# A change to a kernel

A Trainium2 kernel in raw Bass. Each change is traced through the code before it is run; then its result is given, and at the end why.

## The inputs

From the reference program:

~~~python
D_MODEL = 1024
BATCH = 1
SEQ = 256
DEPTH = 2
DEC_BATCH = 8
DEC_SEQ = 4
PAST_LEN = 2048
PAGE_SIZE = 128
W_A = D_MODEL // 2
CONV_A = 3
W_B = D_MODEL // 2
POOL_WINDOWS = (2, 4, 8, 16)
N_POOL_GROUPS = len(POOL_WINDOWS)
POOL_GROUP = W_B // N_POOL_GROUPS
POOL_BUF = max(POOL_WINDOWS) - 1
W_C = D_MODEL
LRU_HEADS = 8
LRU_HEAD_DIM = W_C // LRU_HEADS
CONV_C = 4
LRU_C = 8.0
W_D = D_MODEL // 2
CONV_D = 31
N_BRANCH = 4
IN_A = 3 * W_A
IN_B = W_B
IN_C = 2 * W_C
IN_D = 2 * W_D
IN_G = N_BRANCH * D_MODEL
OFF_B = IN_A
OFF_C = OFF_B + IN_B
OFF_D = OFF_C + IN_C
OFF_G = OFF_D + IN_D
IN_TOTAL = OFF_G + IN_G
PEER_HEADS = 8
N_KEYS = 128
N_EXPERTS = N_KEYS * N_KEYS
KEY_DIM = 128
PEER_TOPK = 16
PEER_BLOCK = 256
EPS = 1e-6
kernel_name = 'hybrid_conv_pool_rglru_conformer_peer_step'
~~~

The reference program's inputs, by name, type and shape:

~~~text
x_prompt: float32 [1, 256, 1024]
x_sample: float32 [8, 4, 1024]
state_conv_a: float32 [2, 8, 2, 512]
state_pool: float32 [2, 8, 15, 512]
state_conv_c: float32 [2, 8, 3, 1024]
state_lru_h: float32 [2, 8, 1024]
state_conv_d: float32 [2, 8, 30, 512]
norm1_g: float32 [2, 1024]
w_in: float32 [2, 1024, 9216]
b_gate: float32 [2, 4096]
conv_a_w: float32 [2, 3, 512]
pool_w: float32 [2, 4, 128, 128]
pool_scale: float32 [2, 512]
conv_c_w: float32 [2, 4, 1024]
conv_c_b: float32 [2, 1024]
lru_wa: float32 [2, 8, 128, 128]
lru_ba: float32 [2, 1024]
lru_wi: float32 [2, 8, 128, 128]
lru_bi: float32 [2, 1024]
lru_lambda: float32 [2, 1024]
conv_d_w: float32 [2, 31, 512]
conv_d_b: float32 [2, 512]
ln_d_g: float32 [2, 512]
ln_d_b: float32 [2, 512]
w_pa: float32 [2, 512, 1024]
w_pb: float32 [2, 512, 1024]
w_pc: float32 [2, 1024, 1024]
w_pd: float32 [2, 512, 1024]
w_out: float32 [2, 1024, 1024]
norm2_g: float32 [2, 1024]
peer_wq: float32 [2, 1024, 2048]
peer_keys: float32 [2, 8, 2, 128, 128]
peer_u: float32 [2, 16384, 1024]
peer_v: float32 [2, 16384, 1024]
final_g: float32 [1024]
~~~

## The kernel

This version passes the check below. Parts that the changes do not touch are left out, as marked.

~~~python
from contextlib import ExitStack
import concourse.bass as bass
from concourse import mybir
F32 = mybir.dt.float32
F32R = mybir.dt.float32r
U32 = mybir.dt.uint32
ALU = mybir.AluOpType
ACT = mybir.ActivationFunctionType
AX = mybir.AxisListType
P = 128
DM = 1024
KC = DM // P
TP, NB, TS = 256, 8, 4
T = TP + NB * TS
DEPTH = 2
EPS = 1e-6
RING = 4
W_A = W_B = W_D = DM // 2
CA = W_A // P
CC = DM // P
CONV = {"a": 3, "c": 4, "d": 31}
POOL_BUF = 15
PAD = {"a": 2, "b": POOL_BUF, "c": 3, "d": 30}
CHUNKS = {"a": CA, "b": CA, "c": CC, "d": CA}
LRU_C = 8.0
HEADS, TOPK, NKEYS = 8, 16, 128
HK = HEADS * TOPK
HC = HEADS * 2
TILES = 3
# ... lines 30 to 38 left out
PCOL = {}
_n = 0
for _name, _w in PARAMS:
    PCOL[_name] = _n
    _n += _w
NPAR = _n
SECTIONS = [("B", 1, (8, 8, 8, 8)), ("C", 4, (8, 8, 8, 8)), ("S", 1, (4, 8, 4, 4)), ("D", 2, (8, 8, 8, 8)),
# ... lines 46 to 50 left out
GROUPS = {name: groups for name, groups, _ in SECTIONS}
# ... lines 52 to 78 left out
class Steps:
    def __init__(self, eng, sem):
        self.eng, self.sem, self.n, self.var = eng, sem, 0, 0
    def did(self, ins):
        ins.then_inc(self.sem, 1)
        self.n += 1
    def settle(self):
        self.eng.wait_ge(self.sem, self.n + self.var)
    def restart(self):
        self.eng.wait_ge(self.sem, self.n)
        self.eng.sem_clear(self.sem)
        self.n = 0
    def loop(self, count, body, per):
        before = self.n
        with self.eng.Fori(0, count) as i:
            self.var = i * per
            body(i)
            assert self.n == before + per, (self.n - before, per)
        self.var = 0
        self.n = before + per * count
def build(nc, w_first, x_in, params_in, final_in, pool_first, ext_in, h0_in, w_in, w_pool, w_lru, w_ab, w_c, w_d, w_out,
          w_q, w_keys, w_u, w_v, x_keep, y_out, ext_out, h_out):
    with ExitStack() as ctx:
        def sem(name):
            return ctx.enter_context(nc.semaphore(name))
        words = 57040
        start = (nc.sbuf_base + 31) // 32 * 32
        ctx.enter_context(nc.sbuf_tensor("arena", [P, words], F32))
# ... lines 107 to 127 left out
        par = keep("par", [NPAR])
# ... lines 129 to 134 left out
        iota16 = keep("iota16", [TOPK])
        iota_tiles = keep("iota_tiles", [P])
        routed = place("routed", NKEYS * T, [TILES, 3, HK])
# ... lines 138 to 157 left out
        d_val, d_gate, cd = over("d_val", "d_val", CA), over("d_gate", "d_gate", CA), over("cd", "cd", CA)
        ua = over("ua", "ua", 3 * CA)
        xconv, yg, rg, ig, aa = (over(n, n, CC) for n in ("xconv", "yg", "rg", "ig", "aa"))
        p_b, y_a = over("p_b", "p_b", CA), over("y_a", "y_a", CA)
        y_b = over("y_b", "p_b", CA)
        wins = [place(f"win{i}", offs["d_gate"] + i * 512, [row("b")])[:, :] for i in range(2)]
        prod_flat = place("prod_flat", offs["prod"], [4 * T])[:, :]
        yb_flat = place("yb_flat", offs["yb_high"], [CA * T])[:, :]
# ... lines 166 to 169 left out
        pair = {"p_b": (over("pb_high", "prod", CA, F32R), over("pb_low", "y_a", CA, F32R)),
# ... lines 171 to 178 left out
        h_last = place("h_last", o_stat + 2 * T, [CC, 1 + NB])
        h0 = place("h0", o_stat + 2 * T + 72, [CC, NB])
        h0a = place("h0a", o_stat + 2 * T + 136, [CC, NB])
        lru = place("lru", o_stat + 2 * T + 200, [8, CC])
# ... lines 183 to 189 left out
        eq = place("eq", o_r + 6144, [HK * TOPK])[:, :]
# ... lines 191 to 198 left out
        posf = place("posf", o_r + 11520, [2, HK])
# ... lines 200 to 203 left out
        bank = [ctx.enter_context(nc.psum_tensor(f"bank{i}", [P, 512], F32)) for i in range(8)]
        first_in, rest_in, par_in = sem("first_in"), sem("rest_in"), sem("par_in")
        x_here = sem("x_here")
        setup_loaded, setup_made = sem("setup_loaded"), sem("setup_made")
        landed = [sem(f"landed{s}") for s in range(RING)]
        gates_free, lru_a = sem("gates_free"), sem("lru_a")
        high_done, low_done = sem("high_done"), sem("low_done")
        half_done = sem("half_done")
        evacuated = sem("evacuated")
        x_raw, x_high, x_saved, x_loaded = (sem(n) for n in ("x_raw", "x_high", "x_saved", "x_loaded"))
        q_low_out = sem("q_low_out")
        q_high_out, c_high_out, c_low_out = (sem(n) for n in ("q_high_out", "c_high_out", "c_low_out"))
        ext_loaded, padded = sem("ext_loaded"), sem("padded")
        squared, sums, rooted, normed = (sem(n) for n in ("squared", "sums", "rooted", "normed"))
        softplus_exp, softplus_arg, softplus_done = sem("softplus_exp"), sem("softplus_arg"), sem("softplus_done")
        d_conv, ln_sum1, ln_centred, ln_squared, ln_sum2, ln_scaled, silu_done = (
# ... lines 220 to 225 stand in the diff
            sem(n) for n in ("scores_done", "scores_out", "selected", "weighed", "gated"))
        turned, turned_out, onehots, spread, spread_out = (
            sem(n) for n in ("turned", "turned_out", "onehots", "spread", "spread_out"))
        odd_onehots, spread_kept, during_gated, tile_gated = (
            sem(n) for n in ("odd_onehots", "spread_kept", "during_gated", "tile_gated"))
        next_high, next_low = sem("next_high"), sem("next_low")
        stored, v_step, route_step = sem("stored"), sem("v_step"), sem("route_step")
        first_sem, last_sem = landed[0], route_step
        def pcol(name, c, n=1):
            return par[:, PCOL[name] + c:PCOL[name] + c + n]
# ... lines 236 to 245 left out
        def by_seq(v):
            return v[:, TP:T].rearrange("p (b t) -> p b t", b=NB)
        def by_seq_all(v):
            return v[:, :, TP:T].rearrange("p c (b t) -> p c b t", b=NB)
        def norm_square(act, c):
            nc.scalar.activation(sq[:, c, :], x[:, c, :], ACT.Square).then_inc(squared, 1)
# ... lines 252 to 263 left out
        def norm_scale(dve, n, gain, split=True):
            for k in range(KC + 1):
                if k < KC:
                    nc.vector.scalar_tensor_tensor(xnf[:, k, :], x[:, k, :], gain[:, k:k + 1], stat[:, 0, :],
                                                   ALU.mult, ALU.mult).then_inc(x_raw, 1)
# ... lines 269 to 282 left out
        def next_low_parts(pool):
            for s in range(2):
                for half in range(2):
                    slot = 2 * s + half
                    pool.wait_ge(next_high, slot + 1)
                    nc.gpsimd.tensor_tensor(w_low[slot][:, :, :], raw[s][:, 4 * half:4 * half + 4, :],
                                            w_high[slot][:, :, :].bitcast(F32), ALU.subtract).then_inc(next_low, 1)
            pool.wait_ge(next_low, 4)
        with nc.Block() as block:
            @block.sync
            def _(sp):
                sp.dma_start(x[:, :, :], x_in.rearrange("p (k t) -> p k t", k=KC)).then_inc(x_here, 16)
                sp.dma_start(par[:, :], params_in[0]).then_inc(par_in, 16)
# ... lines 296 to 339 left out
        with nc.Fori(0, DEPTH) as layer:
            with nc.Block() as block:
                @block.sync
                def _(sp):
# ... lines 344 to 350 left out
                    for s in range(RING):
                        nc.sync.sem_inc(landed[s], 16)
# ... lines 353 to 356 left out
                    sp.dma_start(h0[:, :, :], h0_in[layer]).then_inc(ext_loaded, 16)
# ... lines 358 to 400 left out
                    sp.dma_start(par[:, :], params_in[layer + 1]).then_inc(par_in, 16)
# ... lines 402 to 405 left out
                def _(pool):
# ... lines 407 to 424 left out
                    nc.gpsimd.sem_inc(low_done, 4)
# ... lines 426 to 465 left out
                def _(pe):
                    res = [bank[s][:, 0:T] for s in range(8)]
                    def product(out, high, low, moving, start, stop):
# ... lines 469 to 509 left out
                            tile("C", g, s, res[s], "x")
                    n = 0
                    for s, src in enumerate(("p_b", "xconv", "xconv", "xconv")):
# ... lines 513 to 516 left out
                        for k0, wh, wl, count in halves("S", 0, s):
                            k0 += 4 * (s == 3)
                            for k in range(4):
                                if s > 0 and k % 2 == 0:
                                    pe.wait_ge(c_conv, (k0 + k) // 2 + 1)
                                if n >= 4:
                                    pe.wait_ge(extra_out, n - 3)
# ... lines 524 to 532 left out
                            tile("A", g, s, res[s], "x")
                    def branch_pairs(name, src, g):
                        turn = BRANCHES[name][1]
                        for s in range(0, RING, 2):
                            pe.wait_ge(evacuated, 2 * g + (EVAC[name] + s // 2 - 1))
                            tile(name, g, s, res[s], "x", evac=False)
                            pe.wait_ge(y_ready, turn + 1)
                            pe.wait_ge(gates_free, 2 * g + (KC * turn + s // 2 + 1))
                            tile(name, g, s + 1, res[5 + s], src, evac=False)
                    def branch(name, src):
                        with pe.Fori(0, GROUPS[name]) as g:
                            branch_pairs(name, src, g)
                    def ln_sum(of, signal):
# ... lines 546 to 552 stand in the diff
                    pe.wait_ge(d_conv, 1)
                    ln_sum(cd, ln_sum1)
                    with pe.Fori(1, 3) as g:
                        branch_pairs("XA", "a", g)
                    pe.wait_ge(ln_squared, 1)
                    ln_sum(d_gate, ln_sum2)
                    branch_pairs("XA", "a", 3)
# ... lines 560 to 566 left out
                    pe.wait_ge(y_ready, 3 + CA)
# ... lines 568 to 590 left out
                    for s in range(RING):
                        for _, wh, wl, count in halves("KEYS", 0, s):
                            for tt in range(TILES):
# ... lines 594 to 601 left out
                                last.then_inc(*((scores_done, 1) if tt < TILES - 1 else (half_done, count)))
# ... lines 603 to 684 left out
                def _(act):
                    A = nc.scalar.activation
                    def split(grp, s, width=8):
                        act.wait_ge(landed[s], 16 * grp + 16)
                        for half in range(width // 4):
                            act.wait_ge(half_done, 8 * grp + (2 * s + half - 3))
                            A(w_high[2 * (s % 2) + half][:, :, :], raw[s][:, 4 * half:4 * half + 4, :], ACT.Copy)\
                                .then_inc(high_done, 2 if width == 4 else 1)
                    def ahead(name, g, s, following=(8, 8)):
                        if s < 2:
                            split(group(name, g), s + 2, WIDTH[name][s + 2])
                        else:
                            split(group(name, g) + 1, s - 2, following[s - 2])
                    def step(name, g, s, out, func=ACT.Copy, following=(8, 8), signal=evacuated, **kw):
                        ahead(name, g, s, following)
                        act.wait_ge(half_done, 2 * number(name, g, s) + 2)
                        A(out, bank[s][:, 0:T], func, **kw).then_inc(signal, 1)
                    nc.scalar.sem_inc(high_done, 4)
                    norm_high(act, 0)
                    act.wait_ge(ext_loaded, 16 * 5)
                    def into_ext(m, name, g, s, c):
                        ahead(name, g, s)
                        act.wait_ge(half_done, 2 * number(name, g, s) + 2)
                        A(prompt_of(ext[m], m, c), bank[s][:, 0:TP], ACT.Copy)
# ... lines 709 to 720 stand in the diff
                                 following=(8, 8) if g == 0 else WIDTH["S"][:2])
                    n = 0
                    for s in range(RING):
                        for half in range(WIDTH["S"][s] // 4):
                            for k in range(4):
                                if k < 3:
                                    act.wait_ge(extra_done, n - n // 4 + 1)
                                else:
                                    act.wait_ge(half_done, 2 * number("S", 0, s) + (half + 1 if WIDTH["S"][s] == 8 else 2))
                                src = bank[4 + n % 4][:, 0:T]
                                c = 4 * half + k + 4 * (s == 3)
                                if s == 0:
                                    ins = A(y_b[:, c, :], src, ACT.Identity, scale=pcol("pool_scale", c))
# ... lines 734 to 741 stand in the diff
                    act.wait_ge(extra_out, 20)
# ... lines 743 to 766 stand in the diff
                            act.wait_ge(gates_free, c + (KC * (turn - 1) + 3))
                        step(name, g, s, gates[:, c, :], ACT.Sigmoid, following=following,
                             bias=par[:, bass.ds(c + (PCOL["b_gate"] + KC * number_of), 1)])
                    def branch_group(name, g, following=None):
                        following = following or WIDTH[name][:2]
                        for s in range(0, RING, 2):
                            gate_of(name, g, s, 2 * g + s // 2, following)
                            ahead(name, g, s + 1, following)
                    for name, after in (("XB", "XC"), ("XC", "XA")):
                        with act.Fori(0, GROUPS[name] - 1) as g:
                            branch_group(name, g)
                        branch_group(name, GROUPS[name] - 1, WIDTH[after][:2])
# ... lines 779 to 781 left out
                    A(d_gate, cd, ACT.Square).then_inc(ln_squared, 1)
                    branch_group("XA", 2)
                    branch_group("XA", 3, WIDTH["DG"][:2])
                    act.wait_ge(y_ready, 3)
                    for m in "bcda":
                        act.dma_start(ext_out[m][layer], ext[m][:, :, TP:TP + tail(m)]).then_inc(stored, 16)
                    act.dma_start(h_out[layer], h_last[:, :, :]).then_inc(stored, 16)
# ... lines 789 to 793 left out
                    for s in range(RING):
                        gate_of("DG", 1, s, 4 + s, WIDTH["DP"][:2])
                        if s == 0:
                            act.wait_ge(ln_scaled, 1)
                            for c in range(CA):
                                if c > 1:
                                    act.wait_ge(y_ready, 3 + c - 1)
                                A(bank[4 + 2 * (c % 2)][:, 0:T], cd[:, c, :], ACT.Silu, bias=pcol("ln_b", c),
                                  scale=pcol("ln_g", c)).then_inc(silu_done, 1)
                    def merged_high(c):
                        act.wait_ge(chunk_summed, c + 1)
                        A(m_high[:, c, :], bank[4 + c % RING][:, 0:T], ACT.Copy).then_inc(chunk_high, 1)
# ... lines 806 to 836 left out
                    A(routed[:, :, 2, :], routed[:, :, 2, :], ACT.Exp).then_inc(weighed, 1)
# ... lines 838 to 845 left out
                    for m in range(DURING):
# ... lines 847 to 849 left out
                        for half in range(2):
# ... lines 851 to 853 left out
                            if half == 1:
                                A(acts[:, BEFORE + m, :], bank[s][:, 0:T], ACT.Gelu_apprx_tanh).then_inc(evacuated, 1)
# ... lines 856 to 865 left out
                    def c_split(i, slot):
                        A(c_high[:, slot, :], acts[:, i, :], ACT.Copy).then_inc(c_high_out, 1)
# ... lines 868 to 915 left out
                def _(dve):
                    V = nc.vector
                    steps = Steps(dve, v_step)
                    did, settle = steps.did, steps.settle
                    def conv_tap(m, sums, out, bias):
                        e, n = ext[m], CHUNKS[m]
                        col = PCOL["conv_" + m]
                        def tap(j, last=False):
                            for c in range(n):
                                w = par[:, bass.ds(j * n + (col + c), 1)]
                                pr = e[:, c, bass.ds(j, TP)]
                                if isinstance(j, int) and j == 0:
                                    b = pcol(bias, c) if bias else 0.0
                                    did(V.tensor_scalar(sums[c], pr, w, b, ALU.mult, ALU.add))
                                else:
# ... lines 931 to 960 stand in the diff
                    def split(src, name, signal=None):
                        high, low = pair[name]
                        did(V.tensor_copy(high, src))
                        settle()
                        last = V.tensor_tensor(low, src, high.bitcast(F32), ALU.subtract)
                        if signal is None:
                            did(last)
                        else:
                            last.then_inc(signal, 1)
# ... lines 970 to 975 stand in the diff
                    for c in range(CA):
                        src, dst, valid = ext["b"][:, c, :], wins[0], 0
                        for level in range(c + 1):
                            d = 1 << level
                            valid += d
                            did(V.tensor_tensor(dst[:, valid:row("b")], src[:, valid:row("b")],
                                                src[:, valid - d:row("b") - d], ALU.add))
                            settle()
                            src, dst = dst, wins[1] if dst is wins[0] else wins[0]
                        w = 2 << c
                        a = PAD["b"]
                        win = src[:, a + TP:row("b")].rearrange("p (b w) -> p b w", b=NB)[:, :, a:a + TS]
                        did(V.scalar_tensor_tensor(p_b[:, c, 16:TP], src[:, a + 16:a + TP], 1.0 / w,
                                                   ext["b"][:, c, a + 16:a + TP], ALU.mult, ALU.subtract))
                        did(V.scalar_tensor_tensor(by_seq(p_b[:, c, :]), win, 1.0 / w, samples_of(ext["b"], "b", c),
                                                   ALU.mult, ALU.subtract))
                        did(V.tensor_tensor(p_b[:, c, 0:16], src[:, a:a + 16], first_cnt[:, c, :], ALU.mult))
                        settle()
# ... lines 994 to 1009 stand in the diff
                            did(V.tensor_copy(xc_high[:, c:c + 2, :], xconv[:, c:c + 2, :]))
                        if c > 0:
# ... lines 1012 to 1076 stand in the diff
                        c = 2 * g + s // 2
                        dve.wait_ge(half_done, 2 * number(name, g, s) + 2)
                        dve.wait_ge(evacuated, 2 * g + (EVAC[name] + s // 2 + 1))
                        out = acc[:, c, :] if turn == 0 else bank[s][:, 0:T]
                        V.tensor_tensor(out, bank[4 + s][:, 0:T], gates[:, c, :], ALU.mult).then_inc(gates_free, 1)
                        for j in taps:
                            settle()
                            d_tap(j, isinstance(j, int) and j == CONV["d"] - 1)
                        if turn > 0:
                            dve.wait_ge(gates_free, c + (KC * turn + 3))
                            did(V.tensor_tensor(acc[:, c, :], acc[:, c, :], bank[s][:, 0:T], ALU.add))
                            if not taps:
                                settle()
                    dve.wait_ge(evacuated, EVAC["A"] + 12)
                    a_sums = [bank[1 + c // 2 * 2][:, c % 2 * TP:(c % 2 + 1) * TP] for c in range(CA)]
                    a_tap = conv_tap("a", a_sums, y_a, None)
                    gb, gc, xv = ua[:, 0:CA, :], ua[:, CA:2 * CA, :], ua[:, 2 * CA:3 * CA, :]
                    def a_part(c):
                        if c == 0:
                            did(V.tensor_tensor(prompt_of(ext["a"], "a"), gc[:, :, 0:TP], xv[:, :, 0:TP], ALU.mult))
# ... lines 1097 to 1103 stand in the diff
                        elif c == 5:
                            for i in range(2):
                                did(V.tensor_tensor(y_a[:, 2 * i:2 * i + 2, 0:TP],
                                                    bank[1 + 2 * i][:, :].rearrange("p (c t) -> p c t", c=2),
                                                    gb[:, 2 * i:2 * i + 2, 0:TP], ALU.mult))
                            did(V.tensor_tensor(by_seq_all(y_a), by_seq_all(y_a), by_seq_all(gb), ALU.mult))
# ... lines 1110 to 1126 stand in the diff
                        for s in (1, 3):
                            merge("XA", g, s, [])
                    for s in (1, 3):
                        merge("XA", 0, s, [])
                    dve.wait_ge(ln_sum1, 1)
                    V.scalar_tensor_tensor(cd, bank[4][:, 0:T].unsqueeze(1).to_broadcast([P, CA, T]), -1.0 / W_D, cd, ALU.mult, ALU.add)\
                     .then_inc(ln_centred, 1)
                    before = steps.n
                    with dve.Fori(1, GROUPS["XA"]) as g:
                        steps.var = g * 2 - 2
# ... lines 1137 to 1140 left out
                    V.sem_inc(merges_done, 1)
# ... lines 1142 to 1147 left out
                    for c in range(CA):
# ... lines 1149 to 1152 left out
                        V.tensor_tensor(d_low[:, c, :], silu, d_high[:, c, :].bitcast(F32), ALU.subtract)\
                         .then_inc(y_ready, 1)
                    m_high, m_low = pair["merged"]
                    dve.wait_ge(evacuated, EVAC["DG"] + KC)
                    for c in range(KC + 1):
# ... lines 1158 to 1161 left out
                        if c > 0:
                            dve.wait_ge(chunk_high, c)
                            V.tensor_tensor(m_low[:, c - 1, :], bank[4 + (c - 1) % RING][:, 0:T],
                                            m_high[:, c - 1, :].bitcast(F32), ALU.subtract).then_inc(chunk_merged, 1)
                        if c < KC:
                            settle()
                            V.tensor_tensor(b, b, acc[:, c, :], ALU.add).then_inc(chunk_summed, 1)
                    for g in range(2):
                        for s in range(RING):
                            dve.wait_ge(half_done, 2 * number("OUT", g, s) + 2)
                            c = 4 * g + s
                            V.tensor_tensor(x[:, c, :], x[:, c, :], bank[s][:, 0:T], ALU.add).then_inc(evacuated, 1)
# ... lines 1174 to 1179 left out
                    with dve.Fori(0, 4) as g:
                        for s in range(RING):
                            dve.wait_ge(q_high_out, RING * g + (s + 1))
                            c = 4 * g + s
                            V.tensor_tensor(q_low[:, c, 0:T], bank[s][:, 0:T], q_high[:, c, 0:T].bitcast(F32),
                                            ALU.subtract).then_inc(q_low_out, 1)
                    n = 0
                    for s in range(RING):
                        for tt in range(TILES):
                            if tt < TILES - 1:
                                dve.wait_ge(scores_done, 2 * s + tt + 1)
# ... lines 1191 to 1197 left out
                    did_r, settle_r = routing.did, routing.settle
# ... lines 1199 to 1214 left out
                    def route(tt):
# ... lines 1216 to 1222 left out
                        first = v4[:, :, 0, :].unsqueeze(3).to_broadcast([P, HEADS, TOPK, TOPK])
                        second = v4[:, :, 1, :].unsqueeze(2).to_broadcast([P, HEADS, TOPK, TOPK])
                        did_r(V.tensor_tensor(cand.rearrange("p h (a b) -> p h a b", a=TOPK), first, second, ALU.add))
                        settle_r()
                        for q in range(HEADS // 4):
                            top16(lambda r: cand[:, 4 * q + r, :], lambda r: best[:, 4 * q + r, :],
                                  lambda r: pos[:, 4 * q + r, :])
                        pf = pos[:, :, :].rearrange("p h k -> p (h k)")
                        did_r(V.tensor_scalar(posab[:, 0, :], pf, 4, None, ALU.logical_shift_right))
                        did_r(V.tensor_scalar(posab[:, 1, :], pf, 15, None, ALU.bitwise_and))
                        settle_r()
# ... lines 1234 to 1254 stand in the diff
                    w3 = routed[:, :, 2, :].rearrange("p t (h k) -> p t h k", h=HEADS)
                    d3 = denom[:, :].rearrange("p (t h) -> p t h", t=TILES)
                    did(V.tensor_reduce(d3, w3, AX.X, ALU.add))
                    settle()
                    did(V.reciprocal(denom[:, :], denom[:, :]))
                    settle()
                    V.tensor_tensor(w3, w3, d3.unsqueeze(3).to_broadcast([P, TILES, HEADS, TOPK]), ALU.mult)\
                     .then_inc(gated, 1)
                    dve.wait_ge(turned, 1)
                    for j in range(3):
                        last = V.tensor_copy(selT[:, j, :], bank[4 + j][:, 0:T])
# ... lines 1266 to 1281 left out
                    def weigh(k):
                        a = acts[:, 0:BEFORE, 4 * k:4 * k + 4]
                        V.tensor_tensor(a, a, bank[4 + k % 2][:, :].rearrange("p (t i) -> p i t", t=4)[:, 0:BEFORE, :],
                                        ALU.mult).then_inc(spread_out, 1)
# ... lines 1286 to 1325 left out
                    def result(c):
                        V.tensor_tensor(x[:, c, :], x_back[:, c, :], bank[c][:, 0:T], ALU.add).then_inc(x_ready, 1)
                    for t in range(RING * GROUPS["VC"]):
                        for slot in range(RING):
                            low_activations(4 * t + NKEYS + slot, 4 * t + slot, slot)
                        if t + 1 in VC_SQUARES:
                            if t + 1 == VC_SQUARES[0]:
                                dve.wait_ge(half_done, 2 * number("VB", GROUPS["VB"] - 1, 3) + 2)
# ... lines 1334 to 1430 left out
~~~

## The check

Each version is built for the chip and then run in the instruction-level simulator with its race detector on. The run must end, and the outputs must be finite and agree with the reference within bounds. A version can fail by a data race, a semaphore race, a deadlock, NaN or inf, wrong values, a read of memory that it has not written, or a refusal by the build. The simulator fills memory that was never written with NaN and refuses most reads of bytes that still belong to an earlier tile.

## Change 1, to the kernel above

~~~diff
--- before.py
+++ after.py
@@ -220,6 +220,7 @@
             sem(n) for n in ("d_conv", "ln_sum1", "ln_centred", "ln_squared", "ln_sum2", "ln_scaled", "silu_done"))
         pooled, extra_done, extra_out, c_conv = (sem(n) for n in ("pooled", "extra_done", "extra_out", "c_conv"))
         lru_exp, lru_ratio, lru_root, y_ready = (sem(n) for n in ("lru_exp", "lru_ratio", "lru_root", "y_ready"))
+        ig_ready, scanned = sem("ig_ready"), sem("scanned")
         merges_done, chunk_summed, chunk_high = (sem(n) for n in ("merges_done", "chunk_summed", "chunk_high"))
         chunk_merged, x_ready = sem("chunk_merged"), sem("x_ready")
         scores_done, scores_out, selected, weighed, gated = (
@@ -546,7 +547,7 @@
                         for k in range(CA):
                             last = nc.tensor.matmul(res[4], ones[:, :], of[:, k, :], start=(k == 0), stop=(k == CA - 1))
                         last.then_inc(signal, 1)
-                    pe.wait_ge(extra_out, 20)
+                    pe.wait_ge(y_ready, 2)
                     branch("XB", "b")
                     branch("XC", "c")
                     branch_pairs("XA", "a", 0)
@@ -709,12 +710,12 @@
                         A(samples_of(ext[m], m, c), by_seq(bank[s][:, 0:T]), ACT.Copy).then_inc(evacuated, 1)
                     for s in range(RING):
                         into_ext("b", "B", 0, s, s)
-                    for g in range(2):
-                        for s in range(RING):
-                            into_ext("c", "C", g, s, 4 * g + s)
-                        if g == 0:
+                        if s == 0:
                             act.wait_ge(softplus_arg, 1)
                             A(lru[:, 1, :], lru[:, 0, :], ACT.Exp, scale=-1.0).then_inc(softplus_exp, 1)
+                    for g in range(2):
+                        for s in range(RING):
+                            into_ext("c", "C", g, s, 4 * g + s)
                     for g in range(2):
                         for s in range(RING):
                             step("C", 2 + g, s, yg[:, 4 * g + s, :], ACT.Gelu_apprx_tanh,
@@ -734,8 +735,8 @@
                                 elif s == 1:
                                     ins = A(rg[:, c, :], src, ACT.Sigmoid, bias=pcol("ba", c))
                                 else:
-                                    ins = A(ig[:, c, :], src, ACT.Sigmoid, bias=pcol("bi", c))
-                                ins.then_inc(extra_out, 1)
+                                    ins = A(src, src, ACT.Sigmoid, bias=pcol("bi", c))
+                                ins.then_inc(extra_out if s < 2 else ig_ready, 1)
                                 n += 1
                         ahead("S", 0, s)
                     act.wait_ge(softplus_done, 1)
@@ -743,24 +744,28 @@
                     def tanh_of(c0):
                         for c in (c0, c0 + 1):
                             act.wait_ge(lru_a, c + 1)
-                            last = A(rg[:, c, :], rg[:, c, :], ACT.Tanh, scale=lru[:, 7, c:c + 1])
-                        return last
+                            if c > 1:
+                                act.wait_ge(lru_ratio, c - 1)
+                            A(bank[5 + c % 2 * 2][:, 0:T], aa[:, c, :], ACT.Square)
+                            A(rg[:, c, :], rg[:, c, :], ACT.Tanh, scale=lru[:, 7, c:c + 1]).then_inc(lru_exp, 1)
                     for s in range(RING):
                         step("D", 0, s, d_val[:, s, :])
                         for c in (2 * s, 2 * s + 1):
                             A(aa[:, c, :], rg[:, c, :], ACT.Exp, scale=lru[:, 6, c:c + 1]).then_inc(lru_a, 1)
                         if s > 0:
-                            last = tanh_of(2 * s - 2)
-                    last = tanh_of(CC - 2)
-                    last.then_inc(lru_exp, 1)
+                            tanh_of(2 * s - 2)
+                    tanh_of(CC - 2)
                     for s in range(RING):
                         step("D", 1, s, d_gate[:, s, :], ACT.Sigmoid)
                     for g in range(3):
                         for s in range(RING):
                             step("A", g, s, ua[:, 4 * g + s, :], following=WIDTH["XB"][:2] if g == 2 else (8, 8))
-                            if (g, s) == (0, 3):
-                                act.wait_ge(lru_ratio, 1)
-                                A(rg, rg, ACT.Sqrt).then_inc(lru_root, 1)
+                            c = 4 * g + s
+                            if c < CC:
+                                act.wait_ge(lru_ratio, c + 1)
+                                if c > 1:
+                                    act.wait_ge(scanned, c - 1)
+                                A(bank[5 + c % 2 * 2][:, 0:T], rg[:, c, :], ACT.Sqrt).then_inc(lru_root, 1)
                     def gate_of(name, g, s, c, following=(8, 8)):
                         number_of, turn = BRANCHES[name]
                         if turn > 0:
@@ -931,30 +936,30 @@
                                     did(V.scalar_tensor_tensor(out[:, c, 0:TP] if last else sums[c], pr, w, sums[c],
                                                                ALU.mult, ALU.add))
                         return tap
-                    def conv_samples(m, out, bias, scratch, spot):
+                    def sample_weights(m, bias, spot):
+                        n, taps = CHUNKS[m], CONV[m]
+                        col = PCOL["conv_" + m]
+                        did(V.tensor_copy(spot[:, 0:taps * n], par[:, col:col + taps * n]))
+                        if bias:
+                            did(V.tensor_copy(spot[:, taps * n:taps * n + n], pcol(bias, 0, n)))
+                        settle()
+                    def conv_samples(m, out, bias, scratch, spot, t0, t1):
                         n, taps = CHUNKS[m], CONV[m]
                         e = ext[m][:, :, PAD[m] + TP:row(m)].rearrange("p c (b w) -> p c b w", b=NB)
-                        col = PCOL["conv_" + m]
                         w, b = spot[:, 0:taps * n], spot[:, taps * n:taps * n + n]
-                        did(V.tensor_copy(w, par[:, col:col + taps * n]))
-                        if bias:
-                            did(V.tensor_copy(b, pcol(bias, 0, n)))
-                        settle()
                         w = w.rearrange("p (j c) -> p c j", c=n).unsqueeze(2).to_broadcast([P, n, NB, taps])
                         size = n * NB * taps
-                        sets = max(1, min(TS, 1152 // size))
-                        product = [scratch[:, i * size:(i + 1) * size].rearrange("p (c b j) -> p c b j", c=n, b=NB)
-                                   for i in range(sets)]
+                        product = {t: scratch[:, (t - t0) * size:(t - t0 + 1) * size]
+                                   .rearrange("p (c b j) -> p c b j", c=n, b=NB) for t in range(t0, t1)}
                         s_out = by_seq_all(out)
-                        for t0 in range(0, TS, sets):
-                            for t in range(t0, t0 + sets):
-                                did(V.tensor_tensor(product[t - t0], e[:, :, :, t:t + taps], w, ALU.mult))
-                            settle()
-                            for t in range(t0, t0 + sets):
-                                did(V.tensor_reduce(s_out[:, :, :, t], product[t - t0], AX.X, ALU.add))
-                            settle()
+                        for t in range(t0, t1):
+                            did(V.tensor_tensor(product[t], e[:, :, :, t:t + taps], w, ALU.mult))
+                        settle()
+                        for t in range(t0, t1):
+                            did(V.tensor_reduce(s_out[:, :, :, t], product[t], AX.X, ALU.add))
+                        settle()
                         if bias:
-                            for t in range(TS):
+                            for t in range(t0, t1):
                                 did(V.tensor_tensor(s_out[:, :, :, t], s_out[:, :, :, t],
                                                     b.unsqueeze(2).to_broadcast([P, n, NB]), ALU.add))
                             settle()
@@ -970,6 +975,32 @@
                     V.sem_inc(gates_free, 2)
                     dve.wait_ge(par_in, 16 * layer + 16)
                     norm_scale(dve, 0, par[:, PCOL["norm1"]:PCOL["norm1"] + KC])
+                    did(V.tensor_scalar(lru[:, 0, :], pcol("lam", 0, CC), -1.0, None, ALU.mult))
+                    settle()
+                    V.tensor_tensor(lru[:, 0, :], lru[:, 0, :], pcol("lam", 0, CC), ALU.max).then_inc(softplus_arg, 1)
+                    dve.wait_ge(softplus_exp, 1)
+                    did(V.tensor_scalar(lru[:, 2, :], lru[:, 1, :], 2.0, None, ALU.add))
+                    settle()
+                    did(V.reciprocal(lru[:, 2, :], lru[:, 2, :]))
+                    settle()
+                    did(V.tensor_tensor(lru[:, 3, :], lru[:, 1, :], lru[:, 2, :], ALU.mult))
+                    settle()
+                    did(V.tensor_tensor(lru[:, 4, :], lru[:, 3, :], lru[:, 3, :], ALU.mult))
+                    settle()
+                    did(V.tensor_scalar(lru[:, 5, :], lru[:, 4, :], 2.0 / 17, 2.0 / 15, ALU.mult, ALU.add))
+                    for k in (13, 11, 9, 7, 5, 3, 1):
+                        settle()
+                        did(V.tensor_tensor(lru[:, 5, :], lru[:, 5, :], lru[:, 4, :], ALU.mult))
+                        settle()
+                        did(V.tensor_scalar(lru[:, 5, :], lru[:, 5, :], 2.0 / k, None, ALU.add))
+                    settle()
+                    did(V.tensor_tensor(lru[:, 5, :], lru[:, 5, :], lru[:, 3, :], ALU.mult))
+                    did(V.tensor_scalar(lru[:, 2, :], pcol("lam", 0, CC), -1.0, 0.0, ALU.mult, ALU.max))
+                    settle()
+                    did(V.tensor_tensor(lru[:, 5, :], lru[:, 5, :], lru[:, 2, :], ALU.add))
+                    settle()
+                    V.tensor_scalar(lru[:, 6, :], lru[:, 5, :], -LRU_C, None, ALU.mult)
+                    V.tensor_scalar(lru[:, 7, :], lru[:, 5, :], LRU_C, None, ALU.mult).then_inc(softplus_done, 1)
                     dve.wait_ge(padded, 1)
                     dve.wait_ge(ext_loaded, 16 * 5)
                     dve.wait_ge(evacuated, EVAC["B"] + 4)
@@ -994,16 +1025,14 @@
                         did(V.tensor_tensor(p_b[:, c, 0:16], p_b[:, c, 0:16], ext["b"][:, c, a:a + 16], ALU.subtract))
                     settle()
                     split(p_b, "p_b", pooled)
-                    did(V.tensor_scalar(lru[:, 0, :], pcol("lam", 0, CC), -1.0, None, ALU.mult))
-                    settle()
-                    V.tensor_tensor(lru[:, 0, :], lru[:, 0, :], pcol("lam", 0, CC), ALU.max).then_inc(softplus_arg, 1)
                     dve.wait_ge(evacuated, EVAC["C"] + 8)
                     c_tap = conv_tap("c", [bank[4 + c // 2][:, c % 2 * TP:(c % 2 + 1) * TP] for c in range(CC)], xconv,
                                      "conv_c_b")
                     for j in range(CONV["c"]):
                         c_tap(j, j == CONV["c"] - 1)
                         settle()
-                    conv_samples("c", xconv, "conv_c_b", yb_flat, bank[4])
+                    sample_weights("c", "conv_c_b", bank[4])
+                    conv_samples("c", xconv, "conv_c_b", yb_flat, bank[4], 0, TS)
                     xc_high, xc_low = pair["xconv"]
                     for c in range(0, CC + 2, 2):
                         if c < CC:
@@ -1012,65 +1041,53 @@
                             dve.wait_ge(v_step, steps.n - (c < CC))
                             V.tensor_tensor(xc_low[:, c - 2:c, :], xconv[:, c - 2:c, :],
                                             xc_high[:, c - 2:c, :].bitcast(F32), ALU.subtract).then_inc(c_conv, 1)
-                    dve.wait_ge(softplus_exp, 1)
-                    did(V.tensor_scalar(lru[:, 2, :], lru[:, 1, :], 2.0, None, ALU.add))
-                    settle()
-                    did(V.reciprocal(lru[:, 2, :], lru[:, 2, :]))
-                    settle()
-                    did(V.tensor_tensor(lru[:, 3, :], lru[:, 1, :], lru[:, 2, :], ALU.mult))
-                    settle()
-                    did(V.tensor_tensor(lru[:, 4, :], lru[:, 3, :], lru[:, 3, :], ALU.mult))
-                    settle()
-                    did(V.tensor_scalar(lru[:, 5, :], lru[:, 4, :], 2.0 / 17, 2.0 / 15, ALU.mult, ALU.add))
-                    for k in (13, 11, 9, 7, 5, 3, 1):
-                        settle()
-                        did(V.tensor_tensor(lru[:, 5, :], lru[:, 5, :], lru[:, 4, :], ALU.mult))
-                        settle()
-                        did(V.tensor_scalar(lru[:, 5, :], lru[:, 5, :], 2.0 / k, None, ALU.add))
-                    settle()
-                    did(V.tensor_tensor(lru[:, 5, :], lru[:, 5, :], lru[:, 3, :], ALU.mult))
-                    did(V.tensor_scalar(lru[:, 2, :], pcol("lam", 0, CC), -1.0, 0.0, ALU.mult, ALU.max))
-                    settle()
-                    did(V.tensor_tensor(lru[:, 5, :], lru[:, 5, :], lru[:, 2, :], ALU.add))
-                    settle()
-                    V.tensor_scalar(lru[:, 6, :], lru[:, 5, :], -LRU_C, None, ALU.mult)
-                    V.tensor_scalar(lru[:, 7, :], lru[:, 5, :], LRU_C, None, ALU.mult).then_inc(softplus_done, 1)
-                    dve.wait_ge(extra_out, 4)
+                    for c in range(CC):
+                        dve.wait_ge(ig_ready, c + 1)
+                        V.tensor_tensor(ig[:, c, :], bank[4 + c % 4][:, 0:T], xconv[:, c, :], ALU.mult).then_inc(extra_out, 1)
                     split(y_b, "b", y_ready)
-                    dve.wait_ge(lru_exp, 1)
-                    did(V.tensor_tensor(ig, ig, xconv, ALU.mult))
-                    settle()
-                    did(V.tensor_tensor(xconv, aa, aa, ALU.mult))
-                    settle()
-                    V.scalar_tensor_tensor(rg, xconv, 1.0, rg, ALU.add, ALU.mult).then_inc(lru_ratio, 1)
+                    def lru_bank(c):
+                        return bank[5 + c % 2 * 2][:, 0:T]
+                    for c in range(CC):
+                        dve.wait_ge(lru_exp, c + 1)
+                        V.scalar_tensor_tensor(rg[:, c, :], lru_bank(c), 1.0, rg[:, c, :], ALU.add, ALU.mult)\
+                         .then_inc(lru_ratio, 1)
+                    did(V.tensor_tensor(h0a[:, :, :], by_seq_all(aa)[:, :, :, 0], h0[:, :, :], ALU.mult))
+                    settle()
+                    did(V.memset(by_seq_all(aa)[:, :, :, 0], 0.0))
+                    did(V.memset(aa[:, :, 0:1], 0.0))
+                    yc_high, yc_low = pair["c"]
+                    for c in range(CC):
+                        state = lru_bank(c)
+                        by_seq_state = by_seq(state)
+                        dve.wait_ge(lru_root, c + 1)
+                        did(V.tensor_tensor(state, state, ig[:, c, :], ALU.mult))
+                        settle()
+                        did(V.tensor_tensor(by_seq_state[:, :, 0], by_seq_state[:, :, 0], h0a[:, c, :], ALU.add))
+                        settle()
+                        did(V.tensor_tensor_scan(state, aa[:, c, :], state, 0.0, ALU.mult, ALU.add))
+                        settle()
+                        did(V.tensor_copy(h_last[:, c, 0:1], state[:, TP - 1:TP]))
+                        did(V.tensor_copy(h_last[:, c, 1:1 + NB], by_seq_state[:, :, TS - 1]))
+                        settle()
+                        did(V.tensor_tensor(state, state, yg[:, c, :], ALU.mult))
+                        settle()
+                        did(V.tensor_copy(yc_high[:, c, :], state))
+                        settle()
+                        V.tensor_tensor(yc_low[:, c, :], state, yc_high[:, c, :].bitcast(F32), ALU.subtract)\
+                         .then_inc(scanned, 1)
+                    dve.wait_ge(scanned, CC)
+                    V.sem_inc(y_ready, 1)
                     dve.wait_ge(evacuated, EVAC["D"] + 8)
                     did(V.tensor_tensor(prompt_of(ext["d"], "d"), d_val[:, :, 0:TP], d_gate[:, :, 0:TP], ALU.mult))
                     did(V.tensor_tensor(samples_of(ext["d"], "d"), by_seq_all(d_val), by_seq_all(d_gate), ALU.mult))
                     settle()
-                    conv_samples("d", cd, "conv_d_b", prod_flat, bank[4])
                     d_tap = conv_tap("d", [bank[4 + c // 2 * 2][:, c % 2 * TP:(c % 2 + 1) * TP] for c in range(CA)], cd,
                                      "conv_d_b")
                     d_tap(0)
-                    dve.wait_ge(lru_root, 1)
-                    did(V.tensor_tensor(ig, ig, rg, ALU.mult))
-                    did(V.tensor_tensor(h0a[:, :, :], by_seq_all(aa)[:, :, :, 0], h0[:, :, :], ALU.mult))
-                    settle()
-                    did(V.tensor_tensor(by_seq_all(ig)[:, :, :, 0], by_seq_all(ig)[:, :, :, 0], h0a[:, :, :], ALU.add))
-                    did(V.memset(by_seq_all(aa)[:, :, :, 0], 0.0))
-                    did(V.memset(aa[:, :, 0:1], 0.0))
-                    settle()
-                    flat = [v.rearrange("p c t -> p (c t)") for v in (xconv, aa, ig)]
-                    did(V.tensor_tensor_scan(flat[0], flat[1], flat[2], 0.0, ALU.mult, ALU.add))
-                    settle()
-                    did(V.tensor_copy(h_last[:, :, 0:1], xconv[:, :, TP - 1:TP]))
-                    did(V.tensor_copy(h_last[:, :, 1:1 + NB], by_seq_all(xconv)[:, :, :, TS - 1]))
-                    did(V.tensor_tensor(rg, xconv, yg, ALU.mult))
-                    settle()
-                    split(rg, "c", y_ready)
                     def d_more(j):
                         settle()
                         d_tap(j + 1)
-                    early = CONV["d"] - 1 - 3 * KC
+                    early = CONV["d"] - 1 - 3 * KC - 2
                     steps.loop(early, d_more, CA)
                     def merge(name, g, s, taps):
                         turn = BRANCHES[name][1]
@@ -1097,7 +1114,8 @@
                             did(V.tensor_tensor(samples_of(ext["a"], "a"), by_seq_all(gc), by_seq_all(xv), ALU.mult))
                             settle()
                         elif c == 1:
-                            conv_samples("a", y_a, None, prod_flat, bank[1])
+                            sample_weights("a", None, bank[1])
+                            conv_samples("a", y_a, None, prod_flat, bank[1], 0, TS)
                         elif c < 5:
                             a_tap(c - 2)
                             settle()
@@ -1110,17 +1128,21 @@
                             settle()
                         elif c == 6:
                             split(y_a, "a", y_ready)
+                    next_tap = early + 1
                     for c in range(KC):
-                        merge("XB", c // 2, 2 * (c % 2) + 1, [early + 1 + c])
+                        n = 1 if c < KC - 2 else 2
+                        merge("XB", c // 2, 2 * (c % 2) + 1, list(range(next_tap, next_tap + n)))
+                        next_tap += n
                         a_part(c)
-                    def late_merges(g):
-                        for s in (1, 3):
-                            j = 4 * g + (early + KC + 1 + s - 1)
-                            merge("XC", g, s, [j, j + 1])
-                    steps.loop(GROUPS["XC"] - 1, late_merges, 2 * (2 * CA + 1))
-                    for s in (1, 3):
-                        j = CONV["d"] - 5 + s
-                        merge("XC", 3, s, [j, j + 1])
+                    spot = bank[3][:, T:T + 32 * CA]
+                    for c in range(KC):
+                        merge("XC", c // 2, 2 * (c % 2) + 1, [next_tap, next_tap + 1])
+                        next_tap += 2
+                        if c == 2:
+                            sample_weights("d", "conv_d_b", spot)
+                        if 2 < c < 3 + TS:
+                            conv_samples("d", cd, "conv_d_b", prod_flat, spot, c - 3, c - 2)
+                    assert next_tap == CONV["d"]
                     settle()
                     V.sem_inc(d_conv, 1)
                     def plain_merges(g):
@@ -1234,21 +1256,32 @@
                         did_r(V.tensor_copy(posf[:, :, :], posab[:, :, :]))
                         settle_r()
                         i4 = idxf[:, :, :].rearrange("p (h c) k -> p h c k", c=2)
-                        e4 = eq.rearrange("p (h k j) -> p h k j", h=HEADS, k=TOPK)
-                        e3 = eq.rearrange("p (s j) -> p s j", j=TOPK)
-                        for c in range(2):
-                            did_r(V.tensor_tensor(e3, posf[:, c, :].unsqueeze(2).to_broadcast([P, HK, TOPK]),
-                                                iota16[:, :].unsqueeze(1).to_broadcast([P, HK, TOPK]), ALU.is_equal))
+                        iota16_here = bank[7][:, 0:TOPK]
+                        for n in range(0, 8, 2):
+                            for q in (n, n + 1):
+                                c, h = q // 4, q % 4 * 2
+                                e3 = bank[4 + q % 2][:, :].rearrange("p (s j) -> p s j", j=TOPK)
+                                did_r(V.tensor_tensor(e3, posf[:, c, h * TOPK:(h + 2) * TOPK].unsqueeze(2)
+                                                      .to_broadcast([P, 2 * TOPK, TOPK]),
+                                                      iota16_here.unsqueeze(1).to_broadcast([P, 2 * TOPK, TOPK]), ALU.is_equal))
                             settle_r()
-                            did_r(V.tensor_tensor(e4, e4, i4[:, :, c, :].unsqueeze(2).to_broadcast([P, HEADS, TOPK, TOPK]),
-                                                ALU.mult))
+                            for q in (n, n + 1):
+                                c, h = q // 4, q % 4 * 2
+                                e4 = bank[4 + q % 2][:, :].rearrange("p (h k j) -> p h k j", h=2, k=TOPK)
+                                did_r(V.tensor_tensor(e4, e4, i4[:, h:h + 2, c, :].unsqueeze(2)
+                                                      .to_broadcast([P, 2, TOPK, TOPK]), ALU.mult))
                             settle_r()
-                            did_r(V.tensor_reduce(routed[:, tt, c, :], e3, AX.X, ALU.add))
+                            for q in (n, n + 1):
+                                c, h = q // 4, q % 4 * 2
+                                e3 = bank[4 + q % 2][:, :].rearrange("p (s j) -> p s j", j=TOPK)
+                                did_r(V.tensor_reduce(routed[:, tt, c, h * TOPK:(h + 2) * TOPK], e3, AX.X, ALU.add))
                             settle_r()
                         V.tensor_tensor(routed[:, tt, 2, :].rearrange("p (h k) -> p h k", h=HEADS), best[:, :, :],
                                         best[:, :, 0:1].to_broadcast([P, HEADS, TOPK]), ALU.subtract)\
                          .then_inc(selected, 1)
                         routing.restart()
+                    did(V.tensor_copy(bank[7][:, 0:TOPK], iota16[:, :]))
+                    settle()
                     with dve.Fori(0, TILES) as tt:
                         route(tt)
                     dve.wait_ge(weighed, 1)
~~~

### Trace

1. The hunks in order.
 - Semaphores `ig_ready` and `scanned` are added, between `y_ready` and `merges_done`.
 - PE: before `branch("XB", "b")` the wait becomes `y_ready` 2.
 - ACT: the softplus Exp moves to just after B's s = 0.
 - ACT, section S: the ig sigmoid is written in place in its PSUM bank and signals `ig_ready`.
 - ACT: `tanh_of` squares `aa` into bank 5 or 7 and signals `lru_exp` per chunk. Sqrt goes per chunk into bank 5 or 7.
 - DVE: `conv_samples` is split up and softplus is moved to the start. ig is multiplied from PSUM, the LRU runs per chunk in banks 5 and 7, and `early` loses 2.
 - DVE: the XB and XC merges carry new tap lists, and the d samples run during XC with `spot` in bank 3.
 - DVE: routing's one-hots move to banks 4 and 5, with iota16 in bank 7.

2. Semaphores. `first_sem, last_sem = landed[0], route_step` encloses both new names in allocation order, so whatever covers that range covers them. The clearing lines themselves are left out.

3. Softplus: can the move deadlock? DVE signals `softplus_arg` after `norm_scale`, then waits for `softplus_exp`. ACT gives that after B's chunk 0, which needs the normed x (already issued by DVE) and `ext_loaded`. `lru[:, 6]` and `lru[:, 7]` are made before `softplus_done`, and ACT waits on that. No cycle appears in the printed lines.

4. Section S counts. The widths (4, 8, 4, 4) give n = 0..3 for the pool, 4..11 for rg and 12..19 for ig.
 - ACT gives 12 to `extra_out`; DVE gives 8 more, each after `ig_ready` c+1.
 - For ig, n = 12 + c, so the bank is 4 + c % 4, the same as DVE's `bank[4 + c % 4]`.
 - At n = 16 PE waits for `extra_out` 13, which is DVE's read of c = 0 in bank 4. That orders the reuse.
 - The removed `dve.wait_ge(extra_out, 4)` guarded y_b. ACT's queue is strict FIFO by the Trainium skill's PSUM page, and DVE has waited for `ig_ready` 8, set after the y_b writes. That closes.
 - DVE's multiply has one PSUM input (the bank) and one SBUF input (xconv), which is legal.

5. Square and ratio. For chunk c the bank is 5 + (c % 2) * 2: even c in bank 5, odd c in bank 7. ACT has passed `act.wait_ge(extra_out, 20)`, so c = 0 and c = 1 find both banks free.
 - c = 2 waits for `lru_ratio` 1, so DVE has read chunk 0 from bank 5.
 - c = 6 waits for 5, so chunk 4 has been read.
 - c = 7 waits for 6, so chunk 5 has been read.
 - After `tanh_of(CC - 2)`, ACT knows only that `lru_ratio` is at least 6. Chunk 6's square in bank 5 and chunk 7's in bank 7 may still be unread by DVE.

6. Sqrt. In A's loop, at g = 0, s = 0, c = 0, the lines are `act.wait_ge(lru_ratio, c + 1)`, hence 1, and no `scanned` wait because `if c > 1` is false. Then `A(bank[5 + c % 2 * 2][:, 0:T], rg[:, c, :], ACT.Sqrt)` writes bank 5. Is DVE's read of chunk 6 in bank 5 finished? That read signals `lru_ratio` 7. The wait asks for 1, and the strongest seen so far is 6.
 - At c = 1 the wait is for 2, the write goes to bank 7, and DVE's read of chunk 7 signals 8.
 - At c = 2 the wait for `scanned` 1 comes after DVE's whole ratio loop, so from there on it is ordered.

7. Could something between close it? Between Tanh 7 and Sqrt 0 ACT runs `step("D", 1, s, ...)` four times and `step("A", 0, 0, ...)`.
 - Those wait on `landed` and `half_done`. `half_done` comes from PE, fed by weights from DMA, ACT and the pool engine.
 - The printed increments of `evacuated` in this phase come from ACT; DVE's come in OUT.
 - PE's first printed wait on DVE here is `pe.wait_ge(y_ready, 2)`, after A.
 - DVE's ratio loop waits on `lru_exp` 7 and 8 and gives only `lru_ratio`.
 - The middle of `tile` is left out, but D and A consume x, which was ready long before.

 No printed line orders DVE's reads of chunks 6 and 7 before ACT's writes of chunks 0 and 1. The accesses cover the same bytes in the same bank on all 128 partitions. The Trainium skill's PSUM page names two engines on one bank and quadrant as a collision, and asks for a semaphore guard by bank.

8. Scan loop. `lru_bank(c)` holds Sqrt's result. DVE waits for `lru_root` c+1 and gives `scanned`; Sqrt c ≥ 2 waits for `scanned` c−1, which is chunk c−2 in the same bank. The memsets on `aa` follow `lru_exp` 8, after the squares have read it. PE writes banks 5 and 7 for XB only after `y_ready` 2, given after `scanned` 8. These close.

9. Taps. `early` = 31 − 1 − 24 − 2 = 4. Tap 0, then 1..4, so `next_tap` = 5. XB takes 6 + 4 = 10, reaching 15; XC takes 16, reaching 31 = `CONV["d"]`. The assert holds.

10. `spot` is `bank[3][:, 288:416]`, with 124 weights and 4 biases. PE's XC outputs are banks 0, 2, 5 and 7; bank 3 holds DVE's own merge result in columns 0..287, and `a_sums` ended in XB. Each d sample step needs 4·8·31 = 992 words, within 1152. The c convolution needs 4·256 = 1024, within 1152. Both fit.

11. Routing. Each e3 is 32·16 = 512 words, one bank. Each operation has a single PSUM input: iota in bank 7, or e4. What PE does to banks 4 to 7 meanwhile is on omitted lines.

12. Weighing. The arithmetic, the deadlock checks and the operand rules hold on the printed lines. The open item is the hand-over of banks 5 and 7 from Square to Sqrt. ACT may overwrite them while DVE's chunk 6 and 7 reads are ordered only by timing, with several ACT instructions in between. The values would probably be right in a run, but a detector of unordered accesses should report ACT's write against DVE's read. The forecast is a data race in PSUM.

Verdict before the run: it fails with a data race (chance of passing: 17 in 100).

### Result

The version failed with a data race.

~~~text
PsumBankConflict: PSUM bank conflict (core 0): Activation WRITE(bank5) and the earlier DVE READ(bank5) both use PSUM bank 5, partitions 0-31, and nothing orders them: the earlier instruction is DVE instruction #142 and engine Activation is only synchronized with DVE instructions through #141.
Prior Instruction I-9536 : DVE TensorScalarPtr wait:S[lru_exp]>=7 out=[dt.float32@rg_93_set+1728:[[2304, 128], [1, 288]]] in=[dt.float32@bank5_set:[[512, 128], [1, 288]], 1, dt.float32@rg_93_set+1728:[[2304, 128], [1, 288]]] op0=AluOpType.add reverse0=False op1=AluOpType.mult reverse1=False apply_transpose=False is_tensor_scalar_addr=False is_scalar_tensor_tensor=True is_tensor_tensor_scan=False negate_second_output=False  update:S[lru_ratio]++1
Current Instruction I-7361 : ACT Activation wait:S[lru_ratio]>=1 out=[dt.float32@bank5_set:[[512, 128], [1, 288]]] in=[dt.float32@rg_93_set:[[2304, 128], [1, 288]], 0, 1, 0] func=ActivationFunctionType.Sqrt  update:S[lru_root]++1
~~~

## Trying a fix

Step 6 found it. DVE instruction #142 is chunk 6's ratio, waiting for `lru_exp` 7 and reading bank 5. ACT's Sqrt of chunk 0 waits only for `lru_ratio` 1. ACT is synchronized through #141, chunk 5. Bank 7 has the same gap, so Sqrt must wait for `CC` ratios.

~~~diff
--- before.py
+++ after.py
@@ -763,5 +763,5 @@
                             c = 4 * g + s
                             if c < CC:
-                                act.wait_ge(lru_ratio, c + 1)
+                                act.wait_ge(lru_ratio, CC)
                                 if c > 1:
                                     act.wait_ge(scanned, c - 1)
~~~

With all 8 ratios counted, both bank 5 and bank 7 have been read before Sqrt writes, and each `rg` chunk is ready. The ratios need only `lru_exp` 8, which ACT gives before this loop, so no cycle arises and no count changes. The remaining risk is a hidden second fault: `prod_flat` during XC, or banks 4, 5 and 7 in routing, whose other users are partly on left-out lines. Chance of passing: 74 in 100.

The patched version passed the check.

The pass confirms that waiting for all 8 ratios orders the bank 5 pair, and by the same count the bank 7 pair; the patched version was not run on a chip. The patch cures the fault and keeps the change's per-chunk form. It asks for one ratio more than Sqrt 0 needs, which is `lru_ratio` 7 for bank 5, so `c + 7` capped at `CC` would do. The forecast's two risks rested on left-out lines, and the check reported neither.

## Why change 1 failed

The deciding rule is on the Trainium skill's PSUM page: accesses by two engines to one bank and quadrant need a semaphore between them. Before the change, Sqrt ran once over `rg` in SBUF after one ratio instruction for all chunks, so this pass reused no PSUM bank and `lru_ratio` 1 covered everything.

On a chip an overlap would raise a collision error and spoil data, but D's four steps and A's first lie between, so whether it happens is unclear.

The trace in hindsight. The forecast was right, by the real cause. Step 6 decided it, with step 5's count that ACT has seen only `lru_ratio` 6; both hold. Step 7 leaned on left-out lines (`tile`, the DMA and pool queues) for the claim that nothing else orders the pair; the message settles that for bank 5. The bank 7 pair in step 6 is not named by the message; the patched version's wait for 8 covers it too. Step 11's doubt about PE in banks 4 to 7 during routing met no complaint in the patched version, which carries those lines unchanged; on a chip that remains open.

To carry over. When a per-chunk pipeline rotates two PSUM banks and a second pass reuses them, check that the second pass's first write to each bank is ordered after the first pass's last read of that bank; here a wait at c + 1 restarts too low.
